# A change to a kernel

A Trainium2 kernel in raw Bass. Each change is traced through the code before it is run; then its result is given, and at the end why.

## The inputs

From the reference program:

~~~python
D_MODEL = 2048
BATCH = 1
SEQ = 256
DEPTH = 1
HEAD_DIM = 128
N_GDN_HEADS = 8
N_MOBA_HEADS = 8
GDN_WIDTH = N_GDN_HEADS * HEAD_DIM
MOBA_WIDTH = N_MOBA_HEADS * HEAD_DIM
MIX_WIDTH = GDN_WIDTH + MOBA_WIDTH
IN_PROJ_WIDTH = 4 * GDN_WIDTH + 2 * N_GDN_HEADS + 3 * MOBA_WIDTH
GDN_CONV = 4
GDN_CHUNK = 64
MOBA_BLOCK = 256
MOBA_TOPK = 3
MOBA_Q_CHUNK = 64
REL_BUCKETS = 32
REL_MAX_DIST = 128
MEM_LEN = 256
N_XATTN_HEADS = 4
XATTN_WIDTH = N_XATTN_HEADS * HEAD_DIM
D_FF = 5632
FFN_CONV = 3
EPS = 1e-6
NEG = -1e30
DEPTH_2 = 2
N_A_LAYERS = max(DEPTH_2 // 2, 1)
N_B_LAYERS = DEPTH_2 - N_A_LAYERS
SSM_EXPAND = 2
D_INNER = SSM_EXPAND * D_MODEL
SSM_HEAD_DIM = 64
SSM_HEADS = D_INNER // SSM_HEAD_DIM
SSM_GROUPS = 8
D_STATE = 128
D_CONV = 4
CHUNK = 128
GN = SSM_GROUPS * D_STATE
CONV_DIM = D_INNER + 2 * GN
D_IN_PROJ = D_INNER + CONV_DIM + SSM_HEADS
ATT_HEAD_DIM = 64
ATT_HEADS = D_MODEL // ATT_HEAD_DIM
KV_HEADS = 4
Q_PER_KV = ATT_HEADS // KV_HEADS
WINDOW = 128
def setup_inputs(seed=0):
    out = dict(first_inputs(seed))
    for name, value in second_inputs(seed + 1).items():
        if name != "x":
            out[name + "_2"] = value
    return out
def setup_inputs(seed=0):
    import zlib
    import numpy as np
    out = dict(_drawn_inputs(seed))
    spreads = {}
    factors = {'gdn_norm_g': 7.437,
     'moba_norm_g': 4.18,
     'xattn_norm_g': 8.0,
     'mem_norm_g': 8.0,
     'ffn_norm_g': 4.477,
     'ffn_conv_b': 6.281,
     'a_conv_b_2': 6.036,
     'a_d_2': 2.733,
     'a_norm_w_2': 64.003,
     'kv_b_2': 8.0,
     'b_q_bias_2': 194.851,
     'b_sinks_2': 36.624}
    for name, (base, spread) in spreads.items():
        noise = np.random.default_rng([zlib.crc32(name.encode()), seed]).standard_normal(out[name].shape)
        drawn = base * np.exp(spread * noise) if base else spread * noise
        out[name] = __import__('jax').numpy.asarray(drawn.astype(out[name].dtype))
    for name, factor in factors.items():
        out[name] = (out[name] * factor).astype(out[name].dtype)
    return out
~~~

## The kernel

This version passes the check below. Parts that the changes do not touch are left out, as marked.

~~~python
import math
from collections import deque
from contextlib import ExitStack
import concourse.bass as bass
from concourse import mybir
import numpy as np
F32 = mybir.dt.float32
F32R = mybir.dt.float32r
I32 = mybir.dt.int32
ACT = mybir.ActivationFunctionType
ALU = mybir.AluOpType
AX = mybir.AxisListType
P = 128
S = 256
# ... lines 15 to 17 left out
HL = 4
AHEAD = 3
ALPHA = 4.0 ** 0.25
PARAMS = [
    ("mix_g", 16), ("xattn_g", 16), ("mem_g", 16), ("ffn_g", 16), ("final_g", 16),
    ("ln_g", 32), ("ln_b", 32), ("gdn_cw", 96), ("gdn_g", 1), ("moba_g", 1),
    ("ffn_cw", 132), ("ffn_cb", 44), ("a_cw", 192), ("a_cb", 48), ("a_nw", 32), ("a_d", 32),
    ("kv_b", 4), ("q_b", 16), ("a_log", 8), ("dt_b", 8), ("dtb2", 1), ("alog2", 1), ("sinks", 32),
# ... lines 26 to 32 stand in the diff
    for name, n in table:
        out[name] = (at, at + n)
        at += n
# ... lines 36 to 41 stand in the diff
    def put(name, v):
        c[:v.shape[0], COFF[name][0]:COFF[name][0] + v.shape[1]] = v
    put("ident", np.eye(P))
    put("U", (i[:, None] <= i[None, :]) * 1.0)
    put("L", (i[:, None] > i[None, :]) * 1.0)
    lev = []
    for l in range(7):
        b = 1 << l
        lev.append((i[:, None] // (2 * b) == i[None, :] // (2 * b))
                   & (i[:, None] % (2 * b) < b) & (i[None, :] % (2 * b) >= b))
    put("lev", np.concatenate(lev, 1) * 1.0)
    put("ones", np.ones((P, P)))
    put("mhalf", np.full((P, 16), -0.5))
    causal = np.where(i[None, :] <= i[:, None], 0.0, NEG)
# ... lines 56 to 70 stand in the diff
    large = 16 + (np.log(nf / np.float32(16)) / np.float32(math.log(8.0)) * np.float32(16)).astype(np.int32)
    bucket = np.where(nn < 16, nn, np.minimum(large, 31))
    oh = np.zeros((33, 384))
    oh[bucket, np.arange(384)] = n >= 0
    oh[32] = n < 0
    put("onehot", oh)
    return c
class Signal:
    def __init__(self, name, handle, counts, freed):
        self.name, self.handle, self.n, self.at = name, handle, 0, {}
        self.counts, self.freed = counts, freed
    def up(self, *event, also=None, frees=None):
        self.n += 1
        self.at[event] = self.n
        if also is not None:
            self.at[also] = self.n
        if frees is not None:
            self.freed[frees] = (self.name, self.n)
        return self.handle, 1
    def land(self, *event):
        self.n += 16
        self.at[event] = self.n
        return self.handle, 16
    def of(self, *event):
        return self.handle, self.counts[self.name][event] if self.counts else 1
class Line:
    def __init__(self, engine):
        self.engine, self.seen = engine, {}
    def wait_ge(self, handle, count):
        if self.seen.get(handle.num, 0) < count:
            self.seen[handle.num] = count
            self.engine.wait_ge(handle, count)
# ... lines 103 to 108 left out
SWA = [None, "rope", None, "lg", "sm", "sn", None, None, None, "bk", None, "pv", "lo"]
GAPS = (1, 2, 1, 2, 2)
BANKS = {
    ("gdn", "sums"): ("S", "D"), ("gdn", "eg"): ("E",), ("gdn", "rows"): ("Q", "K", "B"), ("gdn", "tv"): ("V",), ("gdn", "tt"): ("T",),
    ("gdn", "kk"): ("A", "C"), ("gdn", "l0"): ("0",), ("gdn", "v0"): ("v0",), ("gdn", "st"): ("st",),
    ("gdn", "xx"): ("xx",), ("gdn", "v1"): ("v1",), ("gdn", "o"): ("o",), ("gdn", "ns"): ("ns",),
    ("gdn", "nr"): ("nr",),
    ("att", "v"): ("v",), ("att", "lg"): ("l0", "l1"), ("att", "bk"): ("k0", "k1"), ("att", "pv"): ("o",),
    ("att", "ns"): ("ns",), ("att", "nr"): ("nr",),
    ("xat", "lg"): ("l",), ("xat", "tr"): ("t",), ("xat", "o"): ("o",),
# ... lines 119 to 128 stand in the diff
    BANKS["gdn", f"a{l}"] = ("a",) if l == 1 else ("a", "t")
    BANKS["gdn", f"b{l}"] = ("b",)
class Plan:
    def __init__(self):
        self.steps, self.products, self.chunks = [], {}, []
        self.bank, self.before = {}, {}
        self.ring = deque(range(3, 8))
# ... lines 136 to 144 left out
    def give_bank(self, label, keep=False):
# ... lines 146 to 148 left out
        self.bank[label], self.before[label] = i, self.held[i]
# ... lines 150 to 195 left out
    def more(self, i):
# ... lines 197 to 202 left out
        for k0, k1 in parts:
# ... lines 204 to 260 left out
        for k0 in (0, CK):
# ... lines 262 to 268 left out
        for k1 in range(0, 16, 4):
# ... lines 270 to 281 left out
        bank, prior = self.big % 3, self.bigs[-3]
# ... lines 283 to 408 left out
    for ti in range(16):
# ... lines 410 to 443 left out
def program(nc, d, out, plan, counts, released):
# ... lines 445 to 456 left out
    XT = sb("XT", [P, 16, S])
# ... lines 458 to 482 left out
    def T2(i):
        return t2s[:, i, :] if i < 12 else t2x[:, i - 12, :]
    def T1(i):
        return t1s[:, i, :]
# ... lines 487 to 492 left out
    def cc(name, i=0, n=P, p=P):
        return con[0:p, COFF[name][0] + i:COFF[name][0] + i + n]
# ... lines 495 to 497 left out
    def bank(*label):
        return banks[plan.bank[label]]
# ... lines 500 to 507 left out
    pe_gdn, pe_att, pe_mem, pe_xat, pe_dt, pe_ssm, pe_kv, pe_swa, pe_ln = (
# ... lines 509 to 511 left out
    act_gdn, act_att, act_mem, act_xat, act_dt, act_ssm, act_rot, act_kv, act_swa, act_ln, act_res = (
        signal("act_" + n) for n in ("gdn", "att", "mem", "xat", "dt", "ssm", "rot", "kv", "swa", "ln", "res"))
    dve_w, dve_x, dve_ev, dve_cv, dve_os, dve_ba, dve_norm = (
        signal("dve_" + n) for n in ("w", "x", "ev", "cv", "os", "ba", "norm"))
    dve_gdn, dve_att, dve_mem, dve_xat, dve_dt, dve_ssm, dve_rot, dve_kv, dve_swa, dve_ln = (
        signal("dve_" + n) for n in ("gdn", "att", "mem", "xat", "dt", "ssm", "rot", "kv", "swa", "ln"))
    pool_acc, pool_sq, pool_norm, pool_cv, pool_gdn, pool_att, pool_mem, pool_up, pool_ssm, pool_swa, pool_ln, pool_x = (
# ... lines 519 to 521 left out
        before = plan.before[label]
# ... lines 523 to 530 left out
    def chunk_n(i):
        name, m, k0, k1, nm = plan.chunks[i]
# ... lines 533 to 595 left out
    def tensor(pe):
        w = Line(pe)
        mm = pe.matmul
        def free(label):
            event = emptied(label)
            if event:
                w.wait_ge(*event)
            return bank(*label)
        def rows(to, columns, n):
            for u in range(n):
                last = pe.transpose(to[:, quarter(u)], columns[:, u:u + 1].broadcast_to([P, P]), ident)
            return last
        def transposed(to, sources):
            at = 0
            for s in sources:
                n = s.shape[0]
                last = pe.transpose(to[:, at:at + n], s, cc("ident", 0, n, n))
                at += P
            return last
        def half_of(key, i, k0, k1, c0, last):
# ... lines 616 to 623 left out
            for k in range(k0, k1):
# ... lines 625 to 631 left out
                at = (k - c0 + p["at"]) * P
# ... lines 633 to 639 left out
        def ba(*what):
            if what[-1] == "p":
# ... lines 642 to 645 left out
                for k in range(16):
                    w.wait_ge(*act_x.of(0, k))
                    w.wait_ge(*dve_x.of(0, k))
                    at = slice(16 * k, 16 * k + 16)
# ... lines 650 to 688 left out
        def gdn(pr, name):
            Q, K, V, Z = gq(pr)
# ... lines 691 to 814 left out
        def att(pr, name):
# ... lines 816 to 829 left out
            elif name == "bk":
                for j in range(2):
                    to = here(f"k{j}")
                    w.wait_ge(*(act_att if j else dve_att).of("sn", pr, j))
                    transposed(to, [lg[j][:, quarter(i)] for i in range(3)]).then_inc(*pe_att.up("bk", pr, j))
# ... lines 835 to 863 left out
        def kvt(m, name):
            to = free(("kvt", m, "t", "t"))
            w.wait_ge(*dve_ev.of(("xkv", m)))
            b = T1(7 + m % 2)
            transposed(to, [b[:, 0:P], b[:, P:S]]).then_inc(*pe_kv.up("x", m))
        def xat(h, name):
            pt = T2(4 + h)
            if name == "lg":
                to = free(("xat", h, "lg", "l"))
                w.wait_ge(*dve_ev.of(("xkv", h)))
                w.wait_ge(*dve_ev.of(("xq", h)))
# ... lines 875 to 888 left out
        def dt(i, k0, c0):
# ... lines 890 to 894 left out
            for k in range(k0, k0 + 4):
                w.wait_ge(*act_x.of(3, k))
                w.wait_ge(*dve_x.of(3, k))
                at = slice((k - c0) * P, (k - c0) * P + 64)
# ... lines 899 to 905 left out
        def time(*what):
            if what[0] == "t":
                to = free(("time", "t", "t"))
                w.wait_ge(*dve_dt.of("da"))
                for j, b in enumerate((4, 5)):
                    for c in range(2):
                        at = (2 * j + c) * 64
                        m = pe.transpose(to[:, at:at + 64], T1(b)[0:64, quarter(c)], cc("ident", 0, 64, 64))
                m.then_inc(*pe_dt.up("t"))
        def ssm(g, name):
# ... lines 916 to 986 left out
        def mid(layer, *name):
            if name[0] == "s":
                to = free(("mid", layer, "s", "s"))
                w.wait_ge(*pool_acc.of("mid", layer, 15))
                mm(to[:, 0:S], ones, ACC[:, :], start=True, stop=True).then_inc(
                    *pe_ln.up("mid", layer))
        def ln(layer, name, m=None):
            if name == "stat":
                last, squares, square = XT[:, 15, :], T1(6), T1(3)
# ... lines 996 to 998 left out
                w.wait_ge(*dve_ev.of(("bo", 1, 15) if layer else ("so", 3, 15)))
                mm(to[:, 0:S], ones, last, start=False, stop=True).then_inc(*pe_ln.up("mean", layer))
# ... lines 1001 to 1004 left out
                w.wait_ge(*dve_ln.of("sqs", layer, 14))
# ... lines 1006 to 1009 left out
                m.then_inc(*pe_ln.up("cols", layer))
            elif name == "sub":
                to = free(("ln", layer, name, m, "c"))
                w.wait_ge(*dve_ln.of("mu", layer))
                for j in range(2):
                    mm(to[:, half(j)], ident, XT[:, m + j, :], start=True, stop=False)
                    last = mm(to[:, half(j)], ident, T1(7), start=False, stop=True)
                last.then_inc(*pe_ln.up("sub", layer, m))
            elif name in ("rows", "more"):
# ... lines 1019 to 1042 stand in the diff
                    hs = slice(64 * h, 64 * h + 64)
                    to = free(("swa", ti, "lg", f"l{h}"))
                    mm(to[:, 0:P], q2[hs, 0:P], KM[hs, kv, 0:P], start=True, stop=True)
                    mm(to[:, P:3 * P], q2[hs, P:S], KM[hs, kv, :], start=True, stop=True).then_inc(
                        *pe_swa.up("lg", ti, h))
            elif name == "bk":
                for h in range(2):
                    to = free(("swa", ti, "bk", f"k{h}"))
                    w.wait_ge(*(act_swa if h else dve_swa).of("sn", ti, h))
                    transposed(to, [lg[h][:, quarter(i)] for i in range(3)]).then_inc(*pe_swa.up("bk", ti, h))
            elif name == "pv":
                to = free(("swa", ti, "pv", "o"))
                w.wait_ge(*act_swa.of("pt", ti, 1))
                w.wait_ge(*act_kv.of("b", 3))
                for h in range(2):
                    o = to[64 * h:64 * h + 64, 0:S]
                    vc = slice(64 * (kv % 2), 64 * (kv % 2) + 64)
                    mm(o, VM[:, kv // 2, 0, vc], pt[h][:, 0:S], start=True, stop=False)
# ... lines 1061 to 1067 stand in the diff
    @block.scalar
    def scalar(act):
        w = Line(act)
        def split(i):
            if i == len(plan.chunks):
                return
            n, r, s = chunk_n(i), i % RAW, i % HL
            w.wait_ge(*ld_raw[r].of(i))
# ... lines 1076 to 1096 left out
        def store(stage, i, source):
# ... lines 1098 to 1100 left out
            act.activation(OS(os_place(stage, i))[0], source, ACT.Copy).then_inc(*act_os.up(stage, i))
# ... lines 1102 to 1124 left out
        def conv_a(key):
# ... lines 1126 to 1129 left out
            w.wait_ge(*dve_ev.of(key))
            conv_places(n)
            at = slice(K - 1, K - 1 + S)
            tap = pc(p["cw"], ci * K + K - 1)
            if key[0][0] == "g":
                act.activation(y, b[:, at], ACT.Copy, scale=tap).then_inc(*act_cv.up("y", key))
            else:
                bias = pc("ffn_cb" if key[0] == "fg" else "a_cb", ci)
                act.activation(y, b[:, at], ACT.Identity, scale=tap, bias=bias).then_inc(*act_cv.up("y", key))
        def conv_places(n):
            if n > 1:
                w.wait_ge(*dve_cv.of("n", n - 2))
            if gate_keys[n][0] == "fg":
                w.wait_ge(*act_os.of("xat", 3))
                w.wait_ge(*dve_os.of("xat", 3))
        def gate_a(key):
# ... lines 1146 to 1149 left out
            else:
                w.wait_ge(*dve_ev.of(key))
            conv_places(n)
            act.activation(T1(2 + n % 2), T1(n % 2), ACT.Tanh, scale=0.5).then_inc(*act_cv.up("th", key))
        def gdn(pr, name):
            Q, K, V, Z = gq(pr)
# ... lines 1156 to 1195 left out
        def att(pr, name):
# ... lines 1197 to 1220 left out
            elif name == "bk":
                w.wait_ge(*pe_att.of("lg", pr, 1))
                for j, pt in enumerate((q, k)):
                    w.wait_ge(*pe_att.of("bk", pr, j))
                    act.activation(pt[:, 0:384], bank("att", pr, "bk", f"k{j}")[:, 0:384], ACT.Copy).then_inc(
                        *act_att.up("pt", pr, j, frees=("att", pr, "bk", f"k{j}")))
            elif name == "pv":
                w.wait_ge(*pe_att.of("o", pr))
                act.activation(v, bank("att", pr, "pv", "o")[:, :], ACT.Square).then_inc(*act_att.up("sq", pr))
# ... lines 1230 to 1233 left out
        def mem(*what):
# ... lines 1235 to 1238 left out
            if (name == "S") == (k > 13):
                before = mem_earlier(k)
                w.wait_ge(*(pe_gdn.of("nr", 3) if before is None else pool_mem.of("add", before)))
                act.activation(T1(8), mem_tile(k), ACT.Square).then_inc(*act_mem.up("sq", k))
            if name == "B":
                if MPLACE[k] > 15:
                    w.wait_ge(*(pe_att.of("bk", 2, 1) if MPLACE[k] > 19 else pe_gdn.of("nr", 3)))
# ... lines 1246 to 1249 left out
        def kvt(m, name):
            w.wait_ge(*pe_kv.of("x", m))
            act.activation(VM[:, m - 4, :, :].rearrange("p a b -> p (a b)"), bank("kvt", m, "t", "t")[:, 0:S],
                           ACT.Copy).then_inc(*act_kv.up("x", m, frees=("kvt", m, "t", "t")))
        def xat(h, name):
# ... lines 1255 to 1303 left out
        def time(*what):
# ... lines 1305 to 1314 left out
        def ssm(g, name):
# ... lines 1316 to 1359 left out
        def rot(name):
# ... lines 1361 to 1372 left out
        def ln(layer, name, j=None):
# ... lines 1374 to 1392 left out
        def mid(layer, *name):
# ... lines 1394 to 1402 left out
        def vd(m, name):
# ... lines 1404 to 1407 left out
        def swa(ti, name):
# ... lines 1409 to 1442 left out
    def vector(dve):
# ... lines 1444 to 1535 left out
        def conv_b(key):
# ... lines 1537 to 1550 left out
            else:
# ... lines 1552 to 1554 left out
                if i > 1:
                    w.wait_ge(*pe_ssm.of("nr", i - 2))
                    w.wait_ge(*act_os.of("ssm", 4 * (i - 2) + 3))
# ... lines 1558 to 1561 left out
        def centred(name, part, m):
            layer = 0 if name == "so" else 1
            w.wait_ge(*dve_ln.of("mid", layer))
            w.wait_ge(*pool_acc.of("mid", layer, 15))
            dve.tensor_tensor(XT[:, m, :], XT[:, m, :], RB[:, :] if layer else T1(7), ALU.subtract).then_inc(
                *dve_ln.up("mid", layer, m))
        def evac(key):
# ... lines 1569 to 1578 left out
            elif kind == "gate":
                if p["n"] > 1:
                    w.wait_ge(*dve_cv.of("n", p["n"] - 2))
                dve.tensor_tensor(T1(p["n"] % 2), ps, RB[:, :], ALU.mult).then_inc(*dve_ev.up(key))
            elif kind == "plain":
# ... lines 1584 to 1593 left out
                dve.tensor_tensor(to, ps, RB[:, :], ALU.mult).then_inc(*dve_ev.up(key))
            elif kind == "res":
                m = key[-1]
                if name == "wo":
                    if key[1] == 0:
                        w.wait_ge(*act_sq.of(0, 7))
                    else:
                        w.wait_ge(*dve_ev.of(("wo", 0, m)))
                elif name == "dn":
# ... lines 1603 to 1605 left out
                    else:
                        w.wait_ge(*dve_ev.of(("dn", key[1] - 1, m)))
                elif name == "so":
                    if key[1] == 0:
                        w.wait_ge(*dve_dt.of("x3", m))
                    elif key[1] == 1:
                        w.wait_ge(*dve_ln.of("mid", 0, m))
                    else:
                        w.wait_ge(*dve_ev.of(("so", key[1] - 1, m)))
                elif key[1] == 0:
                    w.wait_ge(*dve_ln.of("mid", 1, m))
                else:
                    w.wait_ge(*dve_ev.of(("bo", 0, m)))
                dve.tensor_tensor(XT[:, m, :], XT[:, m, :], ps, ALU.add).then_inc(*dve_ev.up(key))
            elif kind == "kv":
                w.wait_ge(*dve_mem.of("rb"))
                m = key[1]
                if m < 4:
                    dve.tensor_tensor(KM[:, m, :], ps, T1(6), ALU.mult).then_inc(*dve_ev.up(key))
                else:
                    if m > 5:
                        w.wait_ge(*pe_kv.of("x", m - 2))
                    dve.tensor_tensor(T1(7 + m % 2), ps, T1(6), ALU.mult).then_inc(*dve_ev.up(key))
            elif kind == "xq":
                w.wait_ge(*dve_norm.of("rb", 1))
                w.wait_ge(*act_os.of("mem", 15))
                dve.tensor_tensor(T1(key[1]), ps, RB[:, :], ALU.mult).then_inc(*dve_ev.up(key))
# ... lines 1633 to 1638 left out
            elif kind == "bkv":
                m = key[1]
                w.wait_ge(*pe_ln.of("cols", 0))
                dve.tensor_scalar(T1(m), ps, pc("kv_b", m), None, ALU.add).then_inc(*dve_ev.up(key))
            elif kind == "swg":
                ti = key[1]
                w.wait_ge(*act_swa.of("th", ti))
                if ti < 4:
                    w.wait_ge(*ld_kd[3].of(1))
                    w.wait_ge(*pool_swa.of("k", 1))
                else:
                    w.wait_ge(*act_os.of("swa", ti - 4))
                dve.scalar_tensor_tensor(T1(ti % 4), T1(8), 1.0, ps, ALU.add, ALU.mult).then_inc(*dve_ev.up(key))
            elif kind == "swq":
# ... lines 1653 to 1659 stand in the diff
            w.wait_ge(*act_x.of(1, m + 1))
            w.wait_ge(*dve_x.of(1, m + 1))
            w.wait_ge(*pool_sq.of(1, 14))
            w.wait_ge(*act_sq.of(1, 15))
            pair = XT[:, m:m + 2, :]
            dve.tensor_tensor(pair, pair, h2(banks[plan.products["xo", m]["bank"]][:, :]), ALU.add).then_inc(
                *dve_ev.up(("xo", m + 1)))
        def store_up(m):
            store("up", m, T2(m % 4)[:, 0:S])
        def gdn(pr, name):
            Q, K, V, Z = gq(pr)
# ... lines 1671 to 1678 left out
                dve.tensor_scalar(SM(GB)[:, 0:8], from_bank("S")[:, 0:8], 0.25, 1e-6, ALU.mult, ALU.add).then_inc(
                    *dve_gdn.up("ms", pr, frees=releases("S")))
# ... lines 1681 to 1697 left out
            elif name == "tt":
                w.wait_ge(*pe_gdn.of("T", pr))
                w.wait_ge(*act_gdn.of("kd", pr))
                dve.tensor_tensor(h2(T1(KDT)), h2(from_bank("T")[:, 0:S]), bc(SM(KD)[:, 0:2], P), ALU.mult).then_inc(
                    *dve_gdn.up("kdt", pr, frees=releases("T")))
            elif name == "kk":
# ... lines 1704 to 1708 left out
                dve.tensor_tensor(u4(ao), u4(at_), rep(cc("lev", 0, P), 4), ALU.mult).then_inc(*dve_gdn.up("ao0", pr))
# ... lines 1710 to 1712 left out
            elif name == "l0":
                w.wait_ge(*pe_gdn.of("l0", pr))
# ... lines 1715 to 1758 left out
        def largest(lg, m, sink, say, *who):
            dve.tensor_reduce(m[:, 0:1], lg[:, 0:P], AX.X, ALU.max).then_inc(*say.up("max0", *who))
            dve.tensor_reduce(m[:, 1:2], lg[:, P:3 * P], AX.X, ALU.max).then_inc(*say.up("max1", *who))
            w.wait_ge(*say.of("max1", *who))
            if sink is None:
                dve.tensor_scalar(m[:, 2:4], m[:, 0:2], -1.0, None, ALU.mult).then_inc(*say.up("neg", *who))
            else:
                dve.tensor_scalar(m[:, 2:4], m[:, 0:2], sink, -1.0, ALU.max, ALU.mult).then_inc(*say.up("neg", *who))
        def scaled(lg, m, say, *who):
            dve.tensor_scalar(lg[:, 0:P], lg[:, 0:P], m[:, 8:9], None, ALU.mult)
            dve.tensor_scalar(lg[:, P:3 * P], lg[:, P:3 * P], m[:, 9:10], None, ALU.mult).then_inc(*say.up("sn", *who))
        def att(pr, name):
            q, k, v, vt, *lg = (T2(i) for i in SETS[pr % 2])
            if name == "lg":
# ... lines 1773 to 1776 left out
                if pr > 1:
                    w.wait_ge(*pe_att.of("bk", pr - 2, 1))
# ... lines 1779 to 1786 left out
            elif name == "sm":
                w.wait_ge(*dve_att.of("l1", pr, 1))
# ... lines 1789 to 1798 left out
            elif name == "pv":
                w.wait_ge(*act_att.of("sq", pr))
                dve.tensor_scalar(vt, bank("att", pr, "pv", "o")[:, :], pc("moba_g"), None, ALU.mult).then_inc(
# ... lines 1802 to 1829 left out
        def xat(h, name):
# ... lines 1831 to 1842 left out
            elif name == "o":
                w.wait_ge(*pe_xat.of("o", h))
                o = T1(4 + h % 2)
                if h > 1:
                    w.wait_ge(*act_os.of("xat", h - 2))
                else:
                    w.wait_ge(*pe_norm.of("sums", 1))
                dve.tensor_copy(o, bank("xat", h, "o", "o")[:, 0:S]).then_inc(*dve_xat.up("o", h, frees=("xat", h, "o", "o")))
            elif name == "lo":
                store("xat", h, T1(4 + h % 2))
        def time(*what):
# ... lines 1854 to 1869 left out
                dve.tensor_copy(tok[:, :, :, :].rearrange("p a b c -> p (a b c)"), bank("time", "t", "t")[:, 0:256]).then_inc(
                    *dve_dt.up("tok", frees=("time", "t", "t")))
# ... lines 1872 to 1881 left out
                dve.tensor_scalar(ACC[:, :], RB[:, :], ALPHA, None, ALU.mult).then_inc(*dve_dt.up("rows"))
# ... lines 1883 to 1890 left out
        def ssm(g, name):
# ... lines 1892 to 1958 left out
        def rot(name):
# ... lines 1960 to 1967 left out
            if name == "a":
                w.wait_ge(*pe_ssm.of("nr", 6))
                w.wait_ge(*act_os.of("ssm", 27))
# ... lines 1971 to 1974 left out
                dve.tensor_scalar(an, an, cc("invf", 0, 1), None, ALU.mult).then_inc(*dve_rot.up("an"))
            elif name[0] == "n":
                w.wait_ge(*dve_rot.of("an"))
                if which:
                    w.wait_ge(*act_rot.of(0))
# ... lines 1980 to 2002 left out
        def ln_squares(layer, m):
            w.wait_ge(*act_ln.of("sq", layer, m))
            if m == 1:
                w.wait_ge(*(pe_swa.of("lg", 15, 1) if layer else act_rot.of(1)))
            else:
                w.wait_ge(*dve_ln.of("sqs", layer, m - 1))
            dve.tensor_tensor(T1(6), T1(6) if m > 1 else T1(0), T1(m % 4), ALU.add).then_inc(*dve_ln.up("sqs", layer, m))
        def mid(layer, *name):
            mu = RB[:, :] if layer else T1(7)
            if name[0] == "s":
                w.wait_ge(*pe_ln.of("mid", layer))
                dve.tensor_scalar(mu, bank("mid", layer, "s", "s")[:, 0:S], 1.0 / 2048, None, ALU.mult).then_inc(
                    *dve_ln.up("mid", layer, frees=("mid", layer, "s", "s")))
        def ln(layer, name, j=None):
            mu = T1(7)
            def centred(m):
                pair = XT[:, m:m + 2, :]
                dve.tensor_tensor(pair, pair, rep(mu, 2), ALU.add).then_inc(*dve_ln.up("sub", layer, m))
# ... lines 2021 to 2024 left out
            if name == "stat":
                w.wait_ge(*pe_ln.of("mean", layer))
                if layer:
                    w.wait_ge(*pe_swa.of("lg", 15, 1))
                dve.tensor_scalar(mu, bank("ln", layer, "stat", "m")[:, 0:S], -1.0 / 2048, None, ALU.mult).then_inc(
# ... lines 2030 to 2032 left out
                w.wait_ge(*dve_ln.of("mu", layer))
                centred(0)
                w.wait_ge(*pe_ln.of("cols", layer))
                mean, var = SM(20)[:, 0:2], SM(20)[:, 2:4]
                dve.tensor_scalar(SM(20)[:, 0:4], bank("ln", layer, "stat", "k")[:, 0:4], 1.0 / 2048, None,
                                  ALU.mult).then_inc(*dve_ln.up("cols", layer, frees=("ln", layer, "stat", "k")))
                w.wait_ge(*dve_ln.of("cols", layer))
                dve.tensor_tensor(mean, mean, mean, ALU.mult).then_inc(*dve_ln.up("mean2", layer))
                w.wait_ge(*dve_ln.of("mean2", layer))
                dve.tensor_tensor(var, var, mean, ALU.subtract).then_inc(*dve_ln.up("var", layer))
                w.wait_ge(*dve_ln.of("var", layer))
                dve.tensor_scalar(var, var, 0.0, 1e-5, ALU.max, ALU.add).then_inc(*dve_ln.up("ms", layer))
                centred(2)
            elif name == "pair":
                w.wait_ge(*pe_ln.of("rows", layer))
                rstd = bank("ln", layer, "rows", "r")[:, 0:S]
                if j > 1:
                    w.wait_ge(*act_ln.of("more", layer))
                    rstd = T1(9)
                for m in (2 * j, 2 * j + 1):
                    if 2 * j in (4, 6):
                        w.wait_ge(*pe_ln.of("sub", layer, 2 * j))
                        x, frees = bank("ln", layer, "sub", 2 * j, "c")[:, half(m % 2)], ("ln", layer, "sub", 2 * j, "c")
                    else:
                        w.wait_ge(*(pool_ln if 2 * j in (10, 12) else dve_ln).of("sub", layer, 2 * j))
                        x, frees = XT[:, m, :], ("ln", layer, "rows", "r")
                    dve.scalar_tensor_tensor(XT[:, m, :], x, pc("ln_g", 16 * layer + m), rstd, ALU.mult, ALU.mult).then_inc(
                        *dve_ln.up("b", layer, m, frees=frees if m in (3, 5, 7) else None))
                if j in (2, 5):
# ... lines 2062 to 2083 stand in the diff
                else:
                    w.wait_ge(*pe_ln.of("cols", 0))
                for h in range(2):
                    w.wait_ge(*pe_swa.of("lg", ti, h))
                    dve.scalar_tensor_tensor(lg[h][:, 0:384], bank("swa", ti, "lg", f"l{h}")[:, 0:384], 0.125,
                                             cc("caus", 0, 384), ALU.mult, ALU.add).then_inc(
                        *dve_swa.up("l", ti, h, frees=("swa", ti, "lg", f"l{h}")))
            elif name == "sm":
                w.wait_ge(*dve_swa.of("l", ti, 1))
                for h in range(2):
                    largest(lg[h], SM(2 * (ti % 4) + h), pc("sinks", 2 * ti + h), dve_swa, ti, h)
            elif name == "sn":
                for h in range(2):
                    m = SM(2 * (ti % 4) + h)
                    w.wait_ge(*act_swa.of("e2", ti, h))
                    dve.tensor_tensor(m[:, 4:6], m[:, 4:6], m[:, 6:8], ALU.add).then_inc(*dve_swa.up("sum", ti, h))
                    w.wait_ge(*dve_swa.of("sum", ti, h))
                    dve.reciprocal(m[:, 8:10], m[:, 4:6]).then_inc(*dve_swa.up("inv", ti, h))
                    if h == 0:
                        w.wait_ge(*dve_swa.of("inv", ti, 0))
                        scaled(lg[0], m, dve_swa, ti, 0)
            elif name == "pv":
                gt = T1(ti % 4)
                w.wait_ge(*pe_swa.of("o", ti))
                w.wait_ge(*dve_ev.of(("wg", ti)))
                dve.scalar_tensor_tensor(gt, bank("swa", ti, "pv", "o")[:, 0:S], 0.5, gt, ALU.mult, ALU.mult).then_inc(
                    *dve_swa.up("o", ti, frees=("swa", ti, "pv", "o")))
            elif name == "lo":
                store("swa", ti, T1(ti % 4))
        does = {"split": split, "xsplit": xsplit, "xsquare": xsquare, "ba": ba, "norm": norm, "convA": conv_a, "cB": conv_b, "gdn": gdn,
                "att": att, "mem": mem, "xat": xat, "evac": evac, "two": two, "xlow": x_low, "lowup": store_up, "time": time, "ssm": ssm, "rot": rot, "mid": mid, "lnsq": ln_squares, "ln": ln,
                "kd": kd, "swa": swa}
        for kind, *what in plan.steps:
            if kind in does:
                does[kind](*what)
    @block.gpsimd
    def gpsimd(pool):
        w = Line(pool)
        mult, add = ALU.mult, ALU.add
        def power(to, columns, n):
            w.wait_ge(*ld_con.of("con"))
            return pool.tensor_tensor(to[:, 0:n], columns[:, 0:n], cc("mhalf", 0, n), ALU.pow)
# ... lines 2126 to 2138 left out
        def residual_next(v, key):
# ... lines 2140 to 2145 left out
            else:
                w.wait_ge(*dve_ev.of(key))
# ... lines 2148 to 2151 left out
                else:
                    w.wait_ge(*dve_os.of("xat", 3))
# ... lines 2154 to 2166 left out
        def add_mid(layer, m):
            w.wait_ge(*(act_res.of("x4", m) if layer else dve_ev.of(("so", 0, m))))
            if m == 0:
                w.wait_ge(*(pe_ln.of("cols", 0) if layer else dve_dt.of("x3", 15)))
                pool.tensor_copy(ACC[:, :], XT[:, 0, :]).then_inc(*pool_acc.up("mid", layer, 0))
            else:
                w.wait_ge(*pool_acc.of("mid", layer, m - 1))
                pool.tensor_tensor(ACC[:, :], ACC[:, :], XT[:, m, :], add).then_inc(*pool_acc.up("mid", layer, m))
        def mid(layer, *name):
            if name[0] == "x":
                add_mid(1, name[1])
        def add_x(layer, key):
# ... lines 2179 to 2181 left out
            w.wait_ge(*dve_ev.of(key))
            if m == 0:
                w.wait_ge(*pe_ln.of("mid", layer))
                pool.tensor_copy(ACC[:, :], XT[:, 0, :]).then_inc(*pool_acc.up("ln", layer, 0))
            else:
                w.wait_ge(*pool_acc.of("ln", layer, m - 1))
                pool.tensor_tensor(ACC[:, :], ACC[:, :], XT[:, m, :], add).then_inc(*pool_acc.up("ln", layer, m))
# ... lines 2189 to 2216 left out
        def gdn(pr, name):
            Q, K, V, Z = gq(pr)
            kb, dec, TTt, Tmt, ao, at_ = T2(KB), T2(DEC), T2(TT), T2(TM), T2(AO[0]), T2(AT)
            gg = SM(1)[:, 4 * pr:4 * pr + 4]
            def level(l):
                w.wait_ge(*dve_gdn.of("AT", pr))
                if l == 2:
                    w.wait_ge(*pe_gdn.of("l0", pr))
# ... lines 2225 to 2227 left out
                pool.tensor_tensor(u4(T2(AO[l % 2])), u4(at_), rep(cc("lev", l * P, P), 4), mult).then_inc(*pool_gdn.up("ao", pr, l))
# ... lines 2229 to 2280 left out
                    pool.tensor_copy(T1(7), T1(8)).then_inc(*pool_mem.up("add", k))
                else:
                    w.wait_ge(*pool_mem.of("add", before))
                    pool.tensor_tensor(T1(7), T1(7), T1(8), add).then_inc(*pool_mem.up("add", k))
        def ssm(g, name):
# ... lines 2286 to 2291 left out
            elif name in ("u0", "u1"):
# ... lines 2293 to 2305 left out
                if hq == 0:
                    w.wait_ge(*ld_par.of("par"))
                    for i in range(4):
                        if g:
                            w.wait_ge(*act_ssm.of("y", g - 1, i))
                        pool.tensor_scalar(SM(14 + i)[:, 0:1], pc("a_d", 4 * g + i), 0.5, None, mult).then_inc(
# ... lines 2312 to 2322 left out
        def ln(layer, name, j=None):
            if name == "stat":
# ... lines 2325 to 2327 left out
                w.wait_ge(*dve_ln.of("mu", layer))
                for m in (10, 12):
                    pair = XT[:, m:m + 2, :]
                    w.wait_ge(*act_ln.of("sq", layer, 15))
                    pool.tensor_tensor(pair, pair, rep(T1(7), 2), add).then_inc(*pool_ln.up("sub", layer, m))
                    if m == 10:
                        w.wait_ge(*dve_ln.of("ms", layer))
                        power(SM(21), SM(20)[:, 2:4], 2).then_inc(*pool_ln.up("r", layer))
            elif layer == 0 and name == "pair":
                m = 2 * j + 1
                w.wait_ge(*act_x.of(4, m))
                pool.tensor_tensor(XL[:, m, :], XT[:, m, :], XH[:, m, :].bitcast(F32), ALU.subtract).then_inc(
# ... lines 2340 to 2355 stand in the diff
                "two": two, "ssm": ssm, "mid": mid, "ln": ln, "kd": kd, "swa": swa}
        for kind, *what in plan.steps:
            if kind in does:
                does[kind](*what)
    @block.sync
    def sync(sp):
        w = Line(sp)
        def issue(i):
            name, m, k0, k1, nm = plan.chunks[i]
# ... lines 2365 to 2369 left out
            if nm == 1:
                sp.dma_start(to, d[name][m, :, k0:k1, :].rearrange("p k c -> p (k c)")).then_inc(*ld_raw[r].land(i))
# ... lines 2372 to 2398 left out
        def att(pr, name):
            if name == "tb":
                for j in range(2):
                    w.wait_ge(*st_tb.of("t"))
                    if pr > 1:
                        w.wait_ge(*dve_att.of("l1", pr - 2, j))
# ... lines 2405 to 2407 left out
        def mem(*what):
            if what[0] == "F":
                k = what[1]
                if k > 13:
                    w.wait_ge(*dve_att.of("l1", 3, k - 14))
# ... lines 2413 to 2416 left out
                else:
                    w.wait_ge(*dve_att.of("l1", 2, k))
                sp.dma_start(mem_tile(k), d["memT"][:, k, :]).then_inc(*ld_mem[mem_raw(k)].land(k))
        def kd(m, name):
            w.wait_ge(*pool_swa.of("k", m))
            w.wait_ge(*pe_ssm.of("l", 7, "1", 1))
            for h in range(2):
                for part in range(2):
                    sp.dma_start(KM[64 * part:64 * part + 64, 2 * m + h, :], T1(m)[64 * h:64 * h + 64, :]).then_inc(
                        *ld_kd[2 * m + h].land(part))
# ... lines 2427 to 2432 left out
        does = {"start": start, "issue": issue, "toep": toep, "att": att, "mem": mem, "kd": kd,
# ... lines 2434 to 2436 left out
                does[kind](*what)
    ctx.close()
    return {s.name: s.at for s in signals}, freed
def tiles(w):
    k, m = w.shape
    return np.ascontiguousarray(w.reshape(k // P, P, m // P, P).transpose(2, 1, 0, 3))
def parts(w, n):
# ... lines 2444 to 2449 stand in the diff
def lay(x):
    a = {k: np.asarray(v) for k, v in x.items()}
    f = lambda n: np.broadcast_to(n.reshape(1, -1), (P, n.size))
    feat = lambda v: np.ascontiguousarray(v[0].T.reshape(16, P, S).transpose(1, 0, 2))
    o = {"xT": feat(a["x"]), "memT": feat(a["mem"])}
    w_in = a["w_in"][0]
    o["w_in"] = tiles(np.concatenate([w_in[:, 0:4096], w_in[:, 4112:]], axis=1))
    ba = w_in[:, 4096:4112].reshape(16, P, 16).transpose(1, 0, 2)
    o["w_ba"] = np.ascontiguousarray(ba.reshape(1, P, 2, P))
    o["w_out"] = parts(a["w_out"][0], 2)
    o["w_xq"] = tiles(a["w_xq"][0])
    o["w_xkv"] = tiles(a["w_xkv"][0])
    o["w_xo"] = tiles(a["w_xo"][0])
    o["w_gate"] = tiles(a["w_gate"][0])
    o["w_up"] = tiles(a["w_up"][0])
    o["w_down"] = parts(a["w_down"][0], 4)
    a_in = a["a_w_in_2"][0]
# ... lines 2467 to 2474 stand in the diff
        "mem_g": cols(a["mem_norm_g"][0]), "ffn_g": cols(a["ffn_norm_g"][0]), "final_g": cols(a["final_norm_g"]),
        "ln_g": cols(a["ln_g_2"]), "ln_b": cols(a["ln_b_2"]), "gdn_cw": taps(a["gdn_conv_w"][0]),
# ... lines 2477 to 2483 stand in the diff
    }
    o["params"] = np.ascontiguousarray(np.concatenate([p[n] for n, _ in PARAMS], axis=1))
    o["consts"] = constants()
    o["rel"] = np.concatenate([a["rel_bias"], np.full((1, 8), NEG, np.float32)])
    o["positions"] = np.ascontiguousarray(np.broadcast_to(a["positions_2"], (P, S)))
    return o
def kernel(**inputs):
# ... lines 2491 to 2499 left out
        rows = nc.dram_tensor("rows", (P, 8 * 384), F32, kind="Internal")
# ... lines 2501 to 2509 left out
~~~

## The check

Each version is built for the chip and then run in the instruction-level simulator with its race detector on. The run must end, and the outputs must be finite and agree with the reference within bounds. A version can fail by a data race, a semaphore race, a deadlock, NaN or inf, wrong values, a read of memory that it has not written, or a refusal by the build. The simulator fills memory that was never written with NaN and refuses most reads of bytes that still belong to an earlier tile.

## Change 1, to the kernel above

~~~diff
--- before.py
+++ after.py
@@ -26,7 +26,7 @@
 ]
 CONSTS = [
     ("ident", 128), ("U", 128), ("L", 128), ("lev", 7 * 128), ("ones", 128),
-    ("caus", 128), ("prev", 128), ("caus2", 128), ("rot", 128), ("invf", 1), ("onehot", 384), ("mhalf", 16),
+    ("caus", 128), ("prev", 128), ("caus2", 128), ("invf", 1), ("onehot", 384), ("mhalf", 16),
 ]
 def offsets(table):
     at, out = 0, {}
@@ -36,6 +36,7 @@
     return out, at
 POFF, PN = offsets(PARAMS)
 COFF, CN = offsets(CONSTS)
+TURNED = np.concatenate([np.arange(8), np.arange(32, 40), np.arange(16, 32), np.arange(8, 16), np.arange(40, 64)])
 def constants():
     i = np.arange(P)
     c = np.zeros((P, CN), np.float32)
@@ -56,15 +57,9 @@
     put("caus", causal)
     put("prev", np.where(i[None, :] > i[:, None], 0.0, NEG))
     put("caus2", causal)
-    rot = np.zeros((P, P))
-    for h in range(2):
-        for d in range(8):
-            rot[64 * h + 8 + d, 64 * h + d] = -1.0
-            rot[64 * h + d, 64 * h + 8 + d] = 1.0
-    put("rot", rot)
     freq = np.float32(500000.0) ** (-np.arange(0, 16, 2, dtype=np.float32) / np.float32(16))
-    d = i % 64
-    put("invf", np.where(d < 16, freq[d % 8], 0.0)[:, None])
+    d = TURNED[i % 64]
+    put("invf", np.where(d < 8, freq[d % 8], np.where(d < 16, -freq[d % 8], 0.0))[:, None])
     n = 255 - np.arange(384)
     nn = np.maximum(n, 0)
     nf = np.maximum(nn, 1).astype(np.float32)
@@ -119,10 +114,10 @@
     ("ssm", "cb"): ("c",), ("ssm", "x0"): ("x0",), ("ssm", "x1"): ("x1",), ("ssm", "ds"): ("d",),
     ("ssm", "st"): ("s", "e"), ("ssm", "yo"): ("y",), ("ssm", "l0"): ("l00", "l01"), ("ssm", "y0"): ("y0",),
     ("ssm", "l1"): ("l10", "l11"), ("ssm", "y1"): ("y1",), ("ssm", "ns"): ("ns",), ("ssm", "nr"): ("nr",),
-    ("swa", "rope"): ("r",), ("swa", "lg"): ("l0", "l1"), ("swa", "bk"): ("k0", "k1"), ("swa", "pv"): ("o",),
+    ("swa", "lg"): ("l0", "l1"), ("swa", "bk"): ("k0", "k1"), ("swa", "pv"): ("o",),
     ("norm", "sums"): ("s",), ("norm", "rows"): ("r",), ("toep", "t"): ("t",), ("ba", "b"): ("t",),
     ("mem", "tok"): ("t",), ("mem", "rows"): ("r",), ("kvt", "t"): ("t",), ("time", "t"): ("t",),
-    ("kd", "rope"): ("r",), ("vd", "t"): ("t",), ("ln", "stat"): ("m", "k"), ("ln", "sub"): ("c",), ("ln", "rows"): ("r",), ("ln", "more"): ("r",),
+    ("vd", "t"): ("t",), ("ln", "stat"): ("m", "k"), ("ln", "sub"): ("c",), ("ln", "rows"): ("r",), ("ln", "more"): ("r",),
     ("mid", "s"): ("s",),
 }
 for l in range(1, 7):
@@ -1019,24 +1014,15 @@
                 to = free(("ln", layer, name, "r"))
                 w.wait_ge(*pool_ln.of("r", layer))
                 rows(to, SM(21), 2).then_inc(*pe_ln.up(name, layer))
-        def rope(label, source, event):
-            to = free((*label, "r"))
-            mm(to[:, 0:S], cc("rot"), source, start=True, stop=True).then_inc(*event)
-        def kd(m, name):
-            w.wait_ge(*dve_ev.of(("bkv", m)))
-            rope(("kd", m, "rope"), T1(m), pe_kv.up("rope", m))
         def vd(m, name):
             to = free(("vd", m, "t", "t"))
             w.wait_ge(*dve_ev.of(("bkv", m)))
             transposed(to, [T1(m)[:, 0:P], T1(m)[:, P:S]]).then_inc(*pe_kv.up("b", m))
         def swa(ti, name):
             kv = ti // 4
-            q, q2 = T1(4 + ti % 2), T1(6 + ti % 2)
+            q2 = T1(6 + ti % 2)
             lg, pt = (T2(1 + 4 * (ti % 4)), T2(2 + 4 * (ti % 4))), (T2(3 + 4 * (ti % 4)), T2(4 + 4 * (ti % 4)))
-            if name == "rope":
-                w.wait_ge(*dve_ev.of(("wq", ti)))
-                rope(("swa", ti, "rope"), q, pe_swa.up("rope", ti))
-            elif name == "lg":
+            if name == "lg":
                 w.wait_ge(*pool_swa.of("q2", ti))
                 w.wait_ge(*ld_kd[kv].of(1))
                 for h in range(2):
@@ -1061,7 +1047,7 @@
                     m = mm(o[:, P:S], VM[:, kv // 2, 1, vc], pt[h][:, S:3 * P], start=False, stop=True)
                 m.then_inc(*pe_swa.up("o", ti))
         does = {"half": half_of, "ba": ba, "toep": toep, "norm": norm, "gdn": gdn, "att": att, "mem": mem,
-                "kvt": kvt, "xat": xat, "dt": dt, "time": time, "ssm": ssm, "mid": mid, "ln": ln, "kd": kd, "vd": vd, "swa": swa}
+                "kvt": kvt, "xat": xat, "dt": dt, "time": time, "ssm": ssm, "mid": mid, "ln": ln, "vd": vd, "swa": swa}
         for kind, *what in plan.steps:
             if kind in does:
                 does[kind](*what)
@@ -1653,7 +1639,6 @@
                 ti = key[1]
                 if ti > 1:
                     w.wait_ge(*pool_swa.of("q2", ti - 2))
-                    w.wait_ge(*pe_swa.of("rope", ti - 2))
                 dve.tensor_scalar(T1(4 + ti % 2), ps, pc("q_b", ti), None, ALU.add).then_inc(*dve_ev.up(key))
         def two(m):
             w.wait_ge(*pe_prod.of(("xo", m + 1)))
@@ -2062,22 +2047,24 @@
                     centred(8 if j == 2 else 14)
                 if layer == 0:
                     x_low(2 * j)
-        def rope(label, to, *who):
+        def rope(source, *who):
             w.wait_ge(*act_rot.of(1))
             if len(rope_users) > 0:
                 w.wait_ge(*pool_swa.of(*rope_users[-1]))
             rope_users.append(who)
-            dve.tensor_tensor(T1(9), bank(*label, "r")[:, 0:S], T2(0)[:, 0:S], ALU.mult).then_inc(
-                *dve_swa.up("u", *who, frees=(*label, "r")))
+            for a in range(0, P, 64):
+                for i, o in ((a, a + 32), (a + 32, a)):
+                    last = dve.tensor_tensor(T1(9)[o:o + 32, :], source[i:i + 32, :], T2(0)[i:i + 32, 0:S], ALU.mult)
+                    last.then_inc(*dve_swa.up("u", o, *who))
         rope_users = []
         def kd(m, name):
-            w.wait_ge(*pe_kv.of("rope", m))
-            rope(("kd", m, "rope"), None, "k", m)
+            w.wait_ge(*dve_ev.of(("bkv", m)))
+            rope(T1(m), "k", m)
         def swa(ti, name):
             lg = T2(1 + 4 * (ti % 4)), T2(2 + 4 * (ti % 4))
             if name == "rope":
-                w.wait_ge(*pe_swa.of("rope", ti))
-                rope(("swa", ti, "rope"), None, "q2", ti)
+                w.wait_ge(*dve_ev.of(("wq", ti)))
+                rope(T1(4 + ti % 2), "q2", ti)
             elif name == "lg":
                 if ti > 3:
                     w.wait_ge(*pe_swa.of("bk", ti - 4, 1))
@@ -2340,16 +2327,18 @@
                     *pool_x.up(4, m))
         def rope(source, to, *who):
             w.wait_ge(*act_rot.of(1))
-            pool.tensor_tensor(to, source, T2(0)[:, S:2 * S], mult).then_inc(*pool_swa.up("cos", *who))
+            if source is None:
+                w.wait_ge(*dve_swa.of("u", 64, *who))
+            pool.tensor_tensor(to, to if source is None else source, T2(0)[:, S:2 * S], mult).then_inc(*pool_swa.up("cos", *who))
             w.wait_ge(*pool_swa.of("cos", *who))
-            w.wait_ge(*dve_swa.of("u", *who))
+            w.wait_ge(*dve_swa.of("u", 64, *who))
             pool.tensor_tensor(to, to, T1(9), add).then_inc(*pool_swa.up(*who))
         def kd(m, name):
-            w.wait_ge(*pe_kv.of("rope", m))
-            rope(T1(m), T1(m), "k", m)
+            w.wait_ge(*dve_ev.of(("bkv", m)))
+            rope(None, T1(m), "k", m)
         def swa(ti, name):
             if name == "rope":
-                w.wait_ge(*pe_swa.of("rope", ti))
+                w.wait_ge(*dve_ev.of(("wq", ti)))
                 w.wait_ge(*(pe_swa.of("lg", ti - 2, 1) if ti > 1 else dve_ln.of("b", 0, 15)))
                 rope(T1(4 + ti % 2), T1(6 + ti % 2), "q2", ti)
         does = {"xsquare": xsquare, "norm": norm, "evac": evac, "gdn": gdn, "att": att, "mem": mem,
@@ -2444,6 +2433,9 @@
     return np.concatenate([tiles(x) for x in np.split(w, n, axis=0)])
 def cols(v):
     return v.reshape(-1, P).T
+def turned(w, n):
+    at = np.arange(n) // 64 * 64 + TURNED[np.arange(n) % 64]
+    return np.concatenate([w[..., at], w[..., n:]], axis=-1)
 def taps(w):
     k, c = w.shape
     return w.reshape(k, c // P, P).transpose(2, 1, 0).reshape(P, -1)
@@ -2467,8 +2459,8 @@
     o["a_w_in"] = tiles(a_in[:, 0:10240])
     o["w_dt"] = tiles(np.concatenate([a_in[:, 10240:]] * 2, axis=1))
     o["a_w_out"] = parts(a["a_w_out_2"][0], 4)
-    o["kv_w"] = tiles(a["kv_w_2"])
-    o["b_w_in"] = tiles(a["b_w_in_2"][0])
+    o["kv_w"] = tiles(turned(a["kv_w_2"], 256))
+    o["b_w_in"] = tiles(turned(a["b_w_in_2"][0], 2048))
     o["b_w_out"] = parts(a["b_w_out_2"][0], 2)
     p = {
         "mix_g": cols(a["mix_norm_g"][0]), "xattn_g": cols(a["xattn_norm_g"][0]),
@@ -2477,7 +2469,7 @@
         "gdn_g": cols(a["gdn_norm_g"][0]), "moba_g": cols(a["moba_norm_g"][0]),
         "ffn_cw": taps(a["ffn_conv_w"][0]), "ffn_cb": cols(a["ffn_conv_b"][0]), "a_cw": taps(a["a_conv_w_2"][0]),
         "a_cb": cols(a["a_conv_b_2"][0]), "a_nw": cols(a["a_norm_w_2"][0]),
-        "a_d": cols(np.repeat(a["a_d_2"][0], 64)), "kv_b": cols(a["kv_b_2"]), "q_b": cols(a["b_q_bias_2"][0]),
+        "a_d": cols(np.repeat(a["a_d_2"][0], 64)), "kv_b": cols(turned(a["kv_b_2"], 256)), "q_b": cols(turned(a["b_q_bias_2"][0], 2048)),
         "a_log": f(a["gdn_a_log"][0]), "dt_b": f(a["gdn_dt_bias"][0]),
         "dtb2": cols(np.tile(a["a_dt_bias_2"][0], 2)), "alog2": cols(np.tile(a["a_log_2"][0], 2)),
         "sinks": f(a["b_sinks_2"][0]),
~~~

### Trace

1. The hunks in order.
- CONSTS loses "rot" (128 columns), so COFF and CN shift.
- TURNED, a row order of 64, is new.
- `constants()` drops the rot matrix, and "invf" takes its sign from TURNED.
- BANKS loses ("swa","rope") and ("kd","rope").
- The tensor engine loses `rope`, `kd` and the swa "rope" branch.
- Evacuation "swq" loses the wait on `pe_swa.of("rope", ti - 2)`.
- Vector `rope` now makes four 32-partition multiplies from SBUF into T1(9), each incrementing dve_swa.
- Pool `rope` waits for "u", 64, and for keys works in place.
- The host permutes kv_w, b_w_in, kv_b and q_b.

2. Is TURNED a permutation? Positions 0..7 hold 0..7, 8..15 hold 32..39, 16..31 hold 16..31, 32..39 hold 8..15, and 40..63 hold 40..63. That makes 64 values, each once. The same order goes to q and k, so the dot product over 64 rows of `q2[hs]` and `KM[hs, kv]` is unchanged.

3. Does the sign come out right? The old matrix gave out[d] = -src[8+d] and out[8+d] = src[d], times sin. Now with i=0, o=32, row 32+d (original 8+d) gets source[d] times the sine table at row d. invf there is +freq, so the result is +src[d]·sin. With i=32, o=0, row d gets source[32+d] times the table at row 32+d. There TURNED is 8+d, invf is -freq, and the result is -src[8+d]·sin. The table is indexed by i, the source row, which is what this sign placement needs.

4. Other rows: positions 8..15 have TURNED 32..39, so invf is 0, the sine is 0 and the cosine is 1. Rows 40..63 behave likewise. The four writes cover 32..63, 0..31, 96..127 and 64..95, so every row of T1(9) is written before pool adds it. The cosine is even, so the minus sign leaves `T2(0)[:, S:2 * S]` alone if the angle reduction accepts negatives. The reduction after `dve.tensor_scalar(an, an, cc("invf", 0, 1), ...)` is in lines left out. Whether its rounding suits negative angles is not printed.

5. Host widths. Four KV heads of 64 give 256 key columns, and `turned(w, 256)` leaves the rest in place. For m=0,1, T1(m) holds two key heads, and `T1(m)[64 * h:64 * h + 64, :]` copies each one whole. kd deals with m=0,1, while `VM` takes the unpermuted values. q is 32·64 = 2048 wide, and the bias is permuted over 2048 with an empty tail. That q stands first in b_w_in is not printed, though the bias width agrees with the count.

6. Operand legality on the Vector engine. Both inputs start at partition i: 0, 32, 64 or 96. The Trainium skill's Vector engine page gives the hang only for an instruction whose two SBUF inputs start in different quadrants. `source[i:i + 32, :]` and `T2(0)[i:i + 32, 0:S]` share one, so no such instruction is created. The output in another quadrant than the output before it only holds the instruction back. Shapes are [32, 256] for all three operands.

7. Semaphore run. For a=0, o is 32 then 0; for a=64, o is 96 then 64. `last.then_inc` is inside the inner loop, so "u", 64 is the fourth and highest count. If the signal stands at n, the four reach n+4. Pool waits for n+4, not for 96's n+3. The ScalarE and VectorE queues are strict FIFO, and all increments come from that one engine. The event keys differ by o and who, so none overwrites another.

8. Key trip m=0. Vector waits `dve_ev.of(("bkv", 0))` and `act_rot.of(1)`, then reads T1(0). Could pool's in-place multiply destroy T1(0) first? `if source is None: w.wait_ge(*dve_swa.of("u", 64, *who))` stands before the multiply, which answers it. Pool then waits "cos" before adding, and sync waits `pool_swa.of("k", m)`. For m=1, vector waits `pool_swa.of("k", 0)` before rewriting T1(9).

9. Query trips. At ti=0, vector waits `("k", 1)` if that is the last user, and reads T1(4); pool multiplies T1(4) into T1(6) after `dve_ln.of("b", 0, 15)`. Both only read T1(4), so they may overlap. At ti=7, T1(5) goes to T1(7) after `pe_swa.of("lg", 5, 1)`. At ti=15, T1(5) goes to T1(7) after lg 13.
Could evacuation ti overwrite T1(4+ti%2) while rope ti-2 still reads it? It waits `pool_swa.of("q2", ti - 2)`. Pool raised that after waiting for the fourth "u", so both readers are finished. The removed PE wait guarded a PE read that no longer exists.

10. The removed PE waits also ordered vector and pool behind earlier PE work. T1(7) at ln "sub" and T1(6) at "stat" were PE reads. Vector waits `pe_ln.of("sub", ...)` and `pe_ln.of("cols", ...)` before the later "b" writes, and pool waits b 15, so T1(6) and T1(7) are covered.
T1(9) as rstd is read by vector itself before rope. T1(2) and T1(3), read by PE in vd, are overwritten by "swg" at ti=2,3. That evacuation waits `act_swa.of("th", ti)`, the tanh of the gate product. The product is a later PE matmul if its step follows vd. The Trainium skill's tensor page has matmuls completing in program order. The step placement is in lines left out, but the dependency path through the product remains.

11. Score tiles. lg writes wait `pe_swa.of("bk", ti - 4, 1)` or `pe_ln.of("cols", 0)` explicitly, and did not rely on rope. PE `lg` still waits `pool_swa.of("q2", ti)` and `ld_kd[kv].of(1)`.

12. Cycles: vector rope ti waits for pool q2 ti-1, which waits for PE lg ti-3 and for vector's own u ti-1, issued earlier. PE lg ti-3 needs q2 ti-3 and banks. Every edge goes back in ti. One engine fewer is in the chain, so no cycle appears.

13. Banks. SWA still carries "rope", but swa on PE falls through all branches for it, and kd is out of PE's table. No printed line still asks for the "r" bank of swa or kd. BANKS already lacks names that SWA uses ("sm", "sn", "lo"), so missing names are tolerated for swa. The kd lookup is not printed. Ring rotation shifts for later labels, and `free` waits on the prior holder by label, so reuse stays ordered.

14. Weighing. No fault is established. The riskiest new access is the pool's in-place write of T1(m) under the vector's cross-quadrant reads, closed by the wait on "u", 64 ahead of the multiply. What remains open is the unseen angle reduction on negative values, which would show as wrong values, and the vd/swg order. The forecast is a pass.

Verdict before the run: it passes the check (chance of passing: 80 in 100).

### Result

The version passed the check. It also gave the right result on a Trainium2 chip.

## Why change 1 passed

A near version failed with a data race:

~~~text
RaceCondition: Serialization hazard (Pool instruction with Q7 core 2 writing SBUF partitions 32-47 then Pool instruction with Q7 core 0 writing SBUF partitions 32-47): the earlier instruction is Pool instruction #526 and engine Pool is only synchronized with Pool instructions through #525 when the current instruction issues; two Q7 cores both reading, or both writing, the same 16 SBUF partitions at the same time can corrupt data and hang the Pool engine (seen on trn2 hardware). Make the Pool engine wait for the earlier instruction's completion before it issues the current one.
Earlier instruction:
[cut]
~~~

From that version to this one (the hunks that bear on the fault; one other is left out):

~~~diff
--- before.py
+++ after.py
@@ -2048,7 +2048,23 @@
                 if layer == 0:
                     x_low(2 * j)
+        def rope(source, *who):
+            w.wait_ge(*act_rot.of(1))
+            if len(rope_users) > 0:
+                w.wait_ge(*pool_swa.of(*rope_users[-1]))
+            rope_users.append(who)
+            for a in range(0, P, 64):
+                for i, o in ((a, a + 32), (a + 32, a)):
+                    last = dve.tensor_tensor(T1(9)[o:o + 32, :], source[i:i + 32, :], T2(0)[i:i + 32, 0:S], ALU.mult)
+                    last.then_inc(*dve_swa.up("u", o, *who))
+        rope_users = []
+        def kd(m, name):
+            w.wait_ge(*dve_ev.of(("bkv", m)))
+            rope(T1(m), "k", m)
         def swa(ti, name):
             lg = T2(1 + 4 * (ti % 4)), T2(2 + 4 * (ti % 4))
-            if name == "lg":
+            if name == "rope":
+                w.wait_ge(*dve_ev.of(("wq", ti)))
+                rope(T1(4 + ti % 2), "q2", ti)
+            elif name == "lg":
                 if ti > 3:
                     w.wait_ge(*pe_swa.of("bk", ti - 4, 1))
@@ -2312,22 +2328,13 @@
         def rope(source, to, *who):
             w.wait_ge(*act_rot.of(1))
-            if roped:
-                w.wait_ge(*pool_swa.of(*roped[-1]))
-            roped.append(who)
-            for a in range(0, P, 64):
-                for i, o in ((a, a + 32), (a + 32, a)):
-                    pool.tensor_tensor(T1(9)[o:o + 32, :], source[i:i + 32, :], T2(0)[i:i + 32, 0:S], mult).then_inc(
-                        *pool_swa.up("u", o, *who))
-            if to is source:
-                w.wait_ge(*pool_swa.of("u", 64, *who))
-            pool.tensor_tensor(to, source, T2(0)[:, S:2 * S], mult).then_inc(*pool_swa.up("cos", *who))
+            if source is None:
+                w.wait_ge(*dve_swa.of("u", 64, *who))
+            pool.tensor_tensor(to, to if source is None else source, T2(0)[:, S:2 * S], mult).then_inc(*pool_swa.up("cos", *who))
             w.wait_ge(*pool_swa.of("cos", *who))
+            w.wait_ge(*dve_swa.of("u", 64, *who))
             pool.tensor_tensor(to, to, T1(9), add).then_inc(*pool_swa.up(*who))
-        roped = []
         def kd(m, name):
             w.wait_ge(*dve_ev.of(("bkv", m)))
-            w.wait_ge(*dve_ln.of("b", 0, 15))
-            k = T1(m)
-            rope(k, k, "k", m)
+            rope(None, T1(m), "k", m)
         def swa(ti, name):
             if name == "rope":
~~~

The fragile point is which engine makes the half-swapped products. The passing version writes them on the vector engine, with `dve.tensor_tensor(T1(9)[o:o + 32, :], source[i:i + 32, :], ...)`. The printed Pool `rope` keeps only full-tile operations: the cosine multiply and the add. Both start at partition 0, so core 2 serves partitions 32-47 each time.

The near version issued the same products as `pool.tensor_tensor(T1(9)[o:o + 32, :], ...)`. Pool cores count from the operand's start partition, so with `o` 32 core 0 writes partitions 32-47. A preceding full-width Pool write gives those partitions to core 2. That matches the message's core 2, then core 0. The part shown names no source lines, but of the printed Pool writes only the product at `o` 32 gives partitions 32-47 to core 0. The earlier, #526, is a Pool operation that starts at partition 0 and reaches partitions 32-47, and Pool had not waited for it. The deciding rule comes from the message; the Trainium skill's GPSIMD page adds that consecutive Pool instructions are no barrier between cores.

The split of work then needs order across engines. `w.wait_ge(*dve_swa.of("u", 64, *who))` holds the in-place key multiply and the add until all four products are written. Both inputs of each product start at `i`, so no quadrant mismatch of inputs arises.

The trace in hindsight. The forecast was right. Steps 6 to 9 carried it: input quadrants, four increments to n+4, the in-place wait and the reuse of T1(9) and T1(4) all recount correctly. The trace never asked which Q7 cores serve which partitions, so the near version's risk was left unexamined.

Step 12 is false in "Every edge goes back in ti": PE lg ti waits `pool_swa.of("q2", ti)`, and the add waits "u" of the same ti. These edges are level; they run from evacuation to products to add to lg, without a loop. "One engine fewer is in the chain" is also false: PE remains through lg, and only its rope matmul is gone. Step 14 speaks of "the vector's cross-quadrant reads", which is wrong: as step 6 says, both inputs start in one quadrant, and only the output lies in another.

Steps 4, 5, 10 and 13 leaned on left-out lines. The result settles the negative angles and the q-column order for these inputs; the vd/swg order held in this run.

To carry over. When such work moves to the vector engine, check that both SBUF inputs start in one quadrant and that Pool waits for the last product.
